# A change to a kernel

A Trainium2 kernel in Tile. Each change is traced through the code before it is run; then its result is given, and at the end why.

## The inputs

From the reference program:

~~~python
D_MODEL = 2048
BATCH = 1
SEQ = 256
DEPTH = 2
HEAD_DIM = 64
N_HEADS_A = D_MODEL // HEAD_DIM
N_KV_A = N_HEADS_A // 8
GROUP_A = N_HEADS_A // N_KV_A
N_HEADS_B = D_MODEL // HEAD_DIM
WINDOW = 128
BLOCK = 128
D_FF = 4 * D_MODEL
N_MIXERS = 2
N_A_LAYERS = (DEPTH + 1) // 2
N_B_LAYERS = DEPTH // 2
RMS_EPS = 1e-5
kernel_name = "hybrid_swa_sink_alibi_stickbreaking_sqrelu"
_drawn_inputs = setup_inputs
def setup_inputs(seed: int = 0) -> dict:
    key = jax.random.key(seed)
    ks = jax.random.split(key, 12)
    d = D_MODEL
    qkv_a = (N_HEADS_A + 2 * N_KV_A) * HEAD_DIM
    qkv_b = 3 * N_HEADS_B * HEAD_DIM
    x = jax.random.normal(ks[0], (BATCH, SEQ, d), jnp.float32)
    a_w_qkv = jax.random.normal(ks[1], (N_A_LAYERS, d, qkv_a), jnp.float32) * d ** -0.5
    a_w_o = jax.random.normal(ks[2], (N_A_LAYERS, N_HEADS_A * HEAD_DIM, d), jnp.float32) * (N_HEADS_A * HEAD_DIM) ** -0.5
    a_sinks = jax.random.normal(ks[3], (N_A_LAYERS, N_HEADS_A), jnp.float32) * 0.5
    b_w_qkv = jax.random.normal(ks[4], (N_B_LAYERS, d, qkv_b), jnp.float32) * d ** -0.5
    b_w_o = jax.random.normal(ks[5], (N_B_LAYERS, N_HEADS_B * HEAD_DIM, d), jnp.float32) * (N_HEADS_B * HEAD_DIM) ** -0.5
    norm_mix = 1.0 + 0.02 * jax.random.normal(ks[6], (DEPTH, d), jnp.float32)
    norm_mlp = 1.0 + 0.02 * jax.random.normal(ks[7], (DEPTH, d), jnp.float32)
    mlp_w_in = jax.random.normal(ks[8], (DEPTH, d, D_FF), jnp.float32) * d ** -0.5
    mlp_w_out = jax.random.normal(ks[9], (DEPTH, D_FF, d), jnp.float32) * D_FF ** -0.5
    final_norm = 1.0 + 0.02 * jax.random.normal(ks[10], (d,), jnp.float32)
    return {"x": x, "a_w_qkv": a_w_qkv, "a_w_o": a_w_o, "a_sinks": a_sinks,
            "b_w_qkv": b_w_qkv, "b_w_o": b_w_o, "norm_mix": norm_mix,
            "norm_mlp": norm_mlp, "mlp_w_in": mlp_w_in, "mlp_w_out": mlp_w_out,
            "final_norm": final_norm}
def setup_inputs(seed=0):
    import zlib
    import numpy as np
    out = dict(_drawn_inputs(seed))
    spreads = {}
    factors = {'norm_mix': 3.948, 'final_norm': 8.187, 'a_sinks': 5.729, 'norm_mlp': 3.301}
    for name, (base, spread) in spreads.items():
        noise = np.random.default_rng([zlib.crc32(name.encode()), seed]).standard_normal(out[name].shape)
        drawn = base * np.exp(spread * noise) if base else spread * noise
        out[name] = __import__('jax').numpy.asarray(drawn.astype(out[name].dtype))
    for name, factor in factors.items():
        out[name] = (out[name] * factor).astype(out[name].dtype)
    return out
~~~

## The kernel

This version passes the check below.

~~~python
import math
from collections import deque
from contextlib import ExitStack
import concourse.bass as bass
import concourse.tile as tile
from concourse import mybir
from concourse.masks import make_identity
from concourse._compat import with_exitstack
F32 = mybir.dt.float32
F32R = mybir.dt.float32r
AF = mybir.ActivationFunctionType
ALU = mybir.AluOpType
AX = mybir.AxisListType
ET = mybir.EngineType
P = 128
S = 256
D = 2048
HD = 64
NH = 32
NKV = 4
DFF = 8192
NDT = D // P
KC = 8
WC = 256
HALF = DFF // 2
EPS = 1e-5
BIG = 1e30
UK = 4
AHEAD = 4
PIECES = 1
RAWS = 3
class WeightStream:
    def __init__(self, nc, pool, specs):
        self.nc, self.pool, self.specs = nc, pool, specs
        self.raws, self.tiles, self.used, self.pieces, self.rest = [], [], 0, 0, None
        self.lead, self.place = 3, 0
    def transfers(self):
        if len(self.raws) < len(self.specs):
            raw = self.pool.tile([P, KC, WC], F32, name="wraw", bufs=RAWS)
            self.raws.append(raw)
            for place, src in self.specs[len(self.raws) - 1]:
                yield self.nc.sync.dma_start(out=place(raw), in_=src)
    def load(self):
        for _ in self.transfers():
            pass
    def split(self):
        nc = self.nc
        unit, piece = divmod(self.pieces, PIECES)
        if unit >= min(self.used + self.lead, len(self.specs) * KC // UK):
            return
        if piece == 0:
            self.tiles.append(self.pool.tile([P, 2, UK, WC], F32R, name="wsplit", bufs=AHEAD + 1))
        n = UK // PIECES
        c, t0 = divmod(unit * UK + piece * n, KC)
        raw, wt = self.raws[c][:, t0 : t0 + n], self.tiles[unit][:, :, piece * n : (piece + 1) * n]
        self.low()
        nc.scalar.copy(out=wt[:, 0], in_=raw)
        self.rest = raw, wt, t0 + n == KC
        self.pieces += 1
    def low(self):
        if self.rest:
            raw, wt, last = self.rest
            self.nc.vector.tensor_tensor(out=wt[:, 1], in0=raw, in1=wt[:, 0].bitcast(F32), op=ALU.subtract)
            self.rest = None
            if last:
                self.load()
    def tick(self):
        if self.place % 2 == 0:
            self.split()
        else:
            self.low()
        self.place += 1
    def next(self):
        self.used += 1
        self.place = 0
        while self.pieces < self.used * PIECES:
            self.split()
        if self.pieces == self.used * PIECES:
            self.low()
        return self.tiles[self.used - 1]
def plain(w, k0, c0):
    src = w[k0 * P : (k0 + KC) * P, c0 : c0 + WC].rearrange("(t p) c -> p t c", p=P)
    return [(lambda raw: raw, src)]
def in_parts(w, k0, c0):
    loads = []
    for t in range(0, KC, UK):
        src = w[(k0 + t) * P : (k0 + t + UK) * P, c0 : c0 + WC].rearrange("(t p) c -> p t c", p=P)
        loads.append((lambda raw, t=t: raw[:, t : t + UK], src))
    return loads
def query_pairs(w, k0, c0, c1):
    loads = []
    for u in range(2):
        for part, c in enumerate((c0, c1)):
            src = w[k0 * P : (k0 + KC) * P, c + u * HD : c + (u + 1) * HD].rearrange("(t p) c -> p t c", p=P)
            o = (2 * u + part) * HD
            loads.append((lambda raw, o=o: raw[:, :, o : o + HD], src))
    return loads
def paired_rows(w, gp, c0):
    loads = []
    for par in range(2):
        r0 = gp * 1024 + par * 512
        src = w[r0 : r0 + 512, c0 : c0 + WC].rearrange("(t d) c -> d t c", d=HD)
        loads.append((lambda raw, par=par: raw[par * HD : (par + 1) * HD], src))
    return loads
@with_exitstack
def trunk_kernel(ctx: ExitStack, tc, x, a_w_qkv, a_w_o, a_sinks, b_w_qkv, b_w_o, norm_mix, norm_mlp,
                 mlp_w_in, mlp_w_out, final_norm, out):
    nc = tc.nc
    x, out = x[0], out[0]
    wqa, woa, wqb, wob = a_w_qkv[0], a_w_o[0], b_w_qkv[0], b_w_o[0]
    halves = (0, KC)
    def columns(w):
        cs = range(0, D, WC)
        return [(k, c) for k in halves for c in cs[:2]] + [(k, c) for c in cs[2:] for k in halves]
    specs = [in_parts(wqa, 0, D), plain(wqa, KC, D)] + [plain(wqa, k, D + WC) for k in halves]
    for gp in range(2):
        for i in range(0, 8, 2):
            c0 = gp * 1024 + i * HD
            specs += [query_pairs(wqa, k, c0, c0 + 512) for k in halves]
    specs += [paired_rows(woa, k // KC, c0) for k, c0 in columns(woa)]
    def mlp_specs(l):
        r = []
        for hf in range(2):
            for c0 in range(hf * HALF, (hf + 1) * HALF, WC):
                r += [plain(mlp_w_in[l], k, c0) for k in halves]
            for c0 in range(0, D, WC):
                r += [plain(mlp_w_out[l], hf * 32 + k, c0) for k in range(0, 32, KC)]
        return r
    specs += mlp_specs(0)
    for c0 in range(0, D, WC):
        for base in (2 * D, D, 0):
            specs += [plain(wqb, k, base + c0) for k in halves]
    specs += [plain(wob, k, c0) for k, c0 in columns(wob)]
    specs += mlp_specs(1)
    const = ctx.enter_context(tc.tile_pool(name="const", bufs=1))
    stat = ctx.enter_context(tc.tile_pool(name="stat", bufs=1))
    wpool = ctx.enter_context(tc.tile_pool(name="wpool", bufs=3))
    psum = ctx.enter_context(tc.tile_pool(name="psum", bufs=1, space=bass.MemoryType.PSUM))
    ctx.enter_context(tc.manual_schedule(engines={ET.PE, ET.Activation, ET.DVE}))
    W = WeightStream(nc, wpool, specs)
    side = deque()
    def between():
        if side:
            for stage in side.popleft():
                stage()
        W.tick()
    def plan(*stages):
        for place, stage in stages:
            while len(side) <= place:
                side.append([])
            side[place].append(stage)
    def drain():
        while side:
            for stage in side.popleft():
                stage()
    def bank(tag, bufs):
        return psum.tile([P, 512], F32, name=tag, bufs=bufs)
    ident = const.tile([P, P], F32, name="ident")
    make_identity(nc, ident)
    ones = const.tile([P, P], F32, name="ones")
    nc.vector.memset(ones, 1.0)
    xT = const.tile([P, NDT, S], F32, name="xT")
    xg = const.tile([P, NDT, 2, S], F32R, name="xg")
    gains = const.tile([P, 5, NDT], F32, name="gains")
    def prep(gain, dts):
        g = [gains[:, gain, dt : dt + 1] for dt in dts]
        for n, dt in enumerate(dts):
            nc.scalar.activation(out=xg[:, dt, 0, :], in_=xT[:, dt, :], func=AF.Copy, scale=g[n])
        for n, dt in enumerate(dts):
            nc.vector.scalar_tensor_tensor(out=xg[:, dt, 1, :], in0=xT[:, dt, :], scalar=g[n],
                                           in1=xg[:, dt, 0, :].bitcast(F32), op0=ALU.mult, op1=ALU.subtract)
    def squares(dts, acc):
        sqs = [stat.tile([P, S], F32, name="sq", tag="ta", bufs=3) if dt else acc for dt in dts]
        def square():
            for sq, dt in zip(sqs, dts):
                nc.scalar.activation(out=sq, in_=xT[:, dt, :], func=AF.Square)
        def add():
            for sq, dt in zip(sqs, dts):
                if dt:
                    nc.vector.tensor_add(out=acc, in0=acc, in1=sq)
        plan((1, square), (2, add))
    def rsqrt(sums, n, name):
        v = stat.tile([P, n], F32, name=f"v{n}", tag="tb", bufs=3)
        nc.vector.tensor_scalar(out=v, in0=sums, scalar1=1.0 / D, scalar2=EPS, op0=ALU.mult, op1=ALU.add)
        s = stat.tile([P, n], F32, name=f"s{n}", tag="tb", bufs=3)
        nc.scalar.sqrt(s, v)
        nc.vector.reciprocal(out=s, in_=s)
        a = stat.tile([P, n], F32, name=f"a{n}", tag="tb", bufs=3)
        nc.vector.scalar_tensor_tensor(out=a, in0=s, scalar=-0.5, in1=s, op0=ALU.mult, op1=ALU.mult)
        nc.vector.tensor_mul(out=a, in0=a, in1=v)
        r = stat.tile([P, n], F32, name=name, bufs=2)
        nc.vector.scalar_tensor_tensor(out=r, in0=a, scalar=1.5, in1=s, op0=ALU.add, op1=ALU.mult)
        return r
    def row_scale(acc):
        b = bank("s", 4)
        nc.tensor.matmul(b[:, :S], lhsT=ones, rhs=acc, start=True, stop=True)
        return rsqrt(b[:, :S], S, "rbc")
    def col_scale(parts):
        b = bank("s", 4)
        for n, part in enumerate(parts):
            for tt in range(2):
                nc.tensor.matmul(b[:, 2 * tt : 2 * tt + 2], lhsT=part[:, tt * P : (tt + 1) * P], rhs=ones[:, :2],
                                 start=(n == tt == 0), stop=(n == len(parts) - 1 and tt == 1))
        return rsqrt(b[:, :4], 4, "rcol")
    def two_banks():
        return [bank("m", 4) for _ in range(2)]
    def chunk(banks, c, nk, act, one=False):
        for t in range(KC):
            kt = c * KC + t
            last = kt == nk - 1
            if t % UK == 0:
                wt = W.next()
            if one:
                for j in range(2):
                    wh, wl = [wt[:, u, t % UK, j * P : (j + 1) * P] for u in range(2)]
                    for n, (w, u) in enumerate(((wh, 0), (wh, 1), (wl, 0))):
                        nc.tensor.matmul(banks[j][:, :S], lhsT=w, rhs=act[:, kt, u, :], start=(kt == 0 and n == 0),
                                         stop=(last and n == 2))
            else:
                for u, cols in ((1, S), (0, 2 * S)):
                    for j in range(2):
                        nc.tensor.matmul(banks[j][:, :cols], lhsT=wt[:, u, t % UK, j * P : (j + 1) * P],
                                         rhs=act[:, kt, : cols // S, :], start=(kt == 0 and u == 1),
                                         stop=(last and u == 0), skip_group_check=True)
            between()
    def proj(nk, act, one=False):
        banks = two_banks()
        for c in range(nk // KC):
            chunk(banks, c, nk, act, one)
        return banks
    def proj_v(act):
        banks = two_banks()
        for kt in range(NDT):
            last = kt == NDT - 1
            if kt % UK == 0:
                wt = W.next()
            for u, cols in ((1, S), (0, 2 * S)):
                for tt in range(2):
                    nc.tensor.matmul(banks[tt][:, :cols], lhsT=act[:, kt, u, tt * P : (tt + 1) * P],
                                     rhs=wt[:, : cols // S, kt % UK, :], start=(kt == 0 and u == 1),
                                     stop=(last and u == 0), skip_group_check=True)
            between()
        return banks
    def summed(tmp, b, name="t"):
        low = stat.tile([P, S], F32, name="low", tag="ta", bufs=3)
        nc.scalar.copy(out=low, in_=b[:, S:])
        t = stat.tile([P, S], F32, name=name, tag="tb", bufs=3)
        nc.vector.tensor_add(out=t, in0=b[:, :S], in1=low)
        return t
    def split(hi, lo, src, wait=None):
        nc.scalar.copy(out=hi, in_=src)
        def low():
            nc.vector.tensor_tensor(out=lo, in0=src, in1=hi.bitcast(F32), op=ALU.subtract)
        if wait is None:
            low()
        else:
            plan((wait, low))
    def scaled(tmp, banks, r, name, one=False):
        ts = [b[:, :S] if one else summed(tmp, b) for b in banks]
        fs = [tmp.tile([P, S], F32, name=f"{name}f", bufs=2) for _ in ts]
        for f, t in zip(fs, ts):
            nc.vector.tensor_mul(out=f, in0=t, in1=r)
        hls = [tmp.tile([P, 2, S], F32R, name=f"{name}hl", bufs=2) for _ in ts]
        def parts():
            for f, hl in zip(fs, hls):
                split(hl[:, 0, :], hl[:, 1, :], f, 0)
        plan((0, parts))
        return list(zip(fs, hls))
    def residual(b, dt, one=False):
        if one:
            nc.vector.tensor_add(out=xT[:, dt, :], in0=b[:, :S], in1=xT[:, dt, :])
            return
        t = stat.tile([P, S], F32, name="res", tag="ta", bufs=3)
        nc.vector.tensor_add(out=t, in0=b[:, :S], in1=xT[:, dt, :])
        nc.vector.tensor_add(out=xT[:, dt, :], in0=b[:, S:], in1=t)
    def ended(banks, j, gain, acc):
        dts = (2 * j, 2 * j + 1)
        for b, dt in zip(banks, dts):
            residual(b, dt)
        prep(gain, dts)
        squares(dts, acc)
    def new_acc():
        return stat.tile([P, S], F32, name="acc", bufs=2)
    def pair_scores(qf, q, kf, k):
        heads = [(slice(hh * HD, (hh + 1) * HD), bank("s", 4)) for hh in range(2)]
        for n, (u, v) in enumerate(((0, 0), (1, 0), (0, 1))):
            for rows, b in heads:
                nc.tensor.matmul(b[:, :S], lhsT=q[rows, u, P:], rhs=k[rows, v, :], start=(n == 0), stop=(n == 2))
        for rows, b in heads:
            nc.tensor.matmul(b[:, S : S + P], lhsT=qf[rows, :P], rhs=kf[rows, :P], start=True, stop=True)
        return [b for _, b in heads]
    def transposed(p, hi, lo):
        b = bank("s", 4)
        for n, src in enumerate((p[:, S : S + P], p[:, 0:P], p[:, P:S])):
            nc.tensor.transpose(b[:, n * P : (n + 1) * P], src, ident)
        split(hi, lo, b[:, : 3 * P].rearrange("p (n q) -> p n q", n=3), 0)
    def out_proj(attnT, gain):
        acc = new_acc()
        first = [two_banks(), two_banks()]
        for c in range(2):
            for j in range(2):
                chunk(first[j], c, NDT, attnT)
                if c:
                    ended(first[j], j, gain, acc)
        for j in range(2, 8):
            ended(proj(NDT, attnT), j, gain, acc)
        return acc
    def rescale(acc, col=False):
        def row():
            scale["row"] = row_scale(acc)
        def column():
            scale["col"] = col_scale([acc])
        plan((9, row))
        if col:
            plan((10, column))
    def values_in(banks, vpad):
        rc = scale["col"]
        for tt, b in enumerate(banks):
            low = stat.tile([P, S], F32, name="low", tag="ta", bufs=3)
            nc.scalar.activation(out=low, in_=b[:, S:], func=AF.Copy, scale=rc[:, 2 * tt : 2 * tt + 1])
            vf = stat.tile([P, 2, 2, HD], F32, name="vf", tag="tb", bufs=3)
            nc.vector.scalar_tensor_tensor(out=vf.rearrange("p g u d -> p (g u d)"), in0=b[:, :S],
                                           scalar=rc[:, 2 * tt : 2 * tt + 1], in1=low, op0=ALU.mult, op1=ALU.add)
            plan((0, lambda tt=tt, vf=vf: split(vpad[:, 0, tt, :, 0::2, :], vpad[:, 1, tt, :, 0::2, :], vf, 0)))
    def query_scale():
        r8 = stat.tile([P, S], F32, name="r8")
        nc.vector.tensor_scalar_mul(out=r8, in0=scale["row"], scalar1=1.0 / math.sqrt(HD))
        return r8
    scale = {}
    with tc.tile_pool(name="attn_a", bufs=1) as tmp, ExitStack() as second:
        k = tmp.tile([P, 2, 2, S], F32R, name="ka")
        kf = tmp.tile([P, 2, S], F32, name="kfa")
        vpad = tmp.tile([P, 2, 2, 2, 3, HD], F32R, name="vpad")
        nc.gpsimd.memset(vpad.bitcast(F32), 0.0)
        sums = tmp.tile([P, 4], F32, name="sums")
        nc.gpsimd.memset(sums, 1.0)
        with tc.tile_pool(name="start", bufs=1) as start:
            xin = [start.tile([P, D], F32, name=f"xin{tt}") for tt in range(2)]
            norms = [norm_mix.rearrange("l (t p) -> (l t) p", p=P), norm_mlp.rearrange("l (t p) -> (l t) p", p=P),
                     final_norm.rearrange("(t p) -> t p", p=P)]
            grows = [start.tile([2 * NDT, P], F32, name="grow0"), start.tile([3 * NDT, P], F32, name="grow1")]
            first = W.transfers()
            for c0, c1 in ((0, 512), (512, 1024), (1024, D)):
                for tt in range(2):
                    nc.sync.dma_start(out=xin[tt][:, c0:c1], in_=x[tt * P : (tt + 1) * P, c0:c1])
                if c0 == 0:
                    nc.sync.dma_start(out=grows[0], in_=norms[0])
                next(first, None)
            nc.sync.dma_start(out=grows[1][: 2 * NDT], in_=norms[1])
            nc.sync.dma_start(out=grows[1][2 * NDT :], in_=norms[2])
            for _ in range(RAWS - 1):
                W.load()
            sinks = tmp.tile([P, NH], F32, name="sinks")
            nc.scalar.dma_start(out=sinks, in_=a_sinks.to_broadcast([P, NH]))
            nsinks = tmp.tile([P, NH], F32, name="nsinks")
            nc.gpsimd.tensor_scalar(out=nsinks, in0=sinks, scalar1=-1.0, scalar2=None, op0=ALU.mult)
            dist = tmp.tile([P, 3 * P], F32, name="dist")
            nc.gpsimd.iota(dist[:, :S], pattern=[[-1, S]], base=P, channel_multiplier=1,
                           allow_small_or_imprecise_dtypes=True)
            nc.gpsimd.affine_select(out=dist[:, :S], in_=dist[:, :S], pattern=[[-1, S]], compare_op=ALU.is_ge,
                                    fill=BIG, base=P, channel_multiplier=1)
            nc.gpsimd.affine_select(out=dist[:, :S], in_=dist[:, :S], pattern=[[1, S]], compare_op=ALU.is_gt,
                                    fill=BIG, base=0, channel_multiplier=-1)
            nc.gpsimd.tensor_copy(out=dist[:, S:], in_=dist[:, P:S])
            warm = start.tile([P, 1], F32, name="warm")
            nc.scalar.activation(out=warm, in_=ones[:, :1], func=AF.Copy)
            def gains_in(n):
                b = bank("s", 4)
                rows = grows[n].shape[0]
                nc.tensor.transpose(b[:, :rows], grows[n], ident[:rows, :rows])
                nc.vector.tensor_copy(out=gains[:, 2 * n : 2 * n + rows // NDT, :].rearrange("p l t -> p (l t)"),
                                      in_=b[:, :rows])
            def turn(dt):
                b = bank("s", 4)
                for tt in range(2):
                    nc.tensor.transpose(b[:, tt * P : (tt + 1) * P], xin[tt][:, dt * P : (dt + 1) * P], ident)
                g = gains[:, 0, dt : dt + 1]
                nc.scalar.activation(out=xg[:, dt, 0, :], in_=b[:, :S], func=AF.Copy, scale=g)
                if dt % 4 != 2:
                    nc.scalar.copy(out=xT[:, dt, :], in_=b[:, :S])
                def low():
                    nc.vector.scalar_tensor_tensor(out=xg[:, dt, 1, :], in0=b[:, :S], scalar=g,
                                                   in1=xg[:, dt, 0, :].bitcast(F32), op0=ALU.mult, op1=ALU.subtract)
                    if dt % 4 == 2:
                        nc.vector.tensor_copy(out=xT[:, dt, :], in_=b[:, :S])
                if dt < 4:
                    low()
                else:
                    plan((0, low))
            def token_squares(tt):
                junk = start.tile([P, D], F32, name="junk")
                nc.scalar.activation(out=junk, in_=xin[tt], func=AF.Square, accum_out=sums[:, 2 * tt : 2 * tt + 1])
            def token_scale():
                scale["col"] = rsqrt(sums, 4, "rcol")
            def spread():
                b = bank("s", 4)
                for tt in range(2):
                    diag = stat.tile([P, P], F32, name="diag", tag="tb", bufs=3)
                    nc.vector.tensor_scalar_mul(out=diag, in0=ident, scalar1=scale["col"][:, 2 * tt : 2 * tt + 1])
                    nc.tensor.matmul(b[:, tt * P : (tt + 1) * P], lhsT=ones, rhs=diag, start=(tt == 0), stop=(tt == 1))
                scale["row"] = stat.tile([P, S], F32, name="rbc", bufs=2)
                nc.scalar.copy(out=scale["row"], in_=b[:, :S])
            def keys_in():
                for gp, b in enumerate(keys):
                    t = summed(tmp, b)
                    nc.vector.tensor_mul(out=kf[:, gp, :], in0=t, in1=scale["row"])
                    plan((0, lambda gp=gp: split(k[:, gp, 0, :], k[:, gp, 1, :], kf[:, gp, :], 0)))
            gains_in(0)
            for dt in range(4):
                turn(dt)
            plan(*[(dt - 4, lambda dt=dt: turn(dt)) for dt in range(4, NDT)], (12, lambda: token_squares(0)))
            keys = proj(NDT, xg)
            W.lead = 3
            plan((5, lambda: token_squares(1)), (4, lambda: gains_in(1)), (6, token_scale), (12, spread), (12, keys_in))
            values_in(proj_v(xg), vpad)
            r8 = query_scale()
        attnT = second.enter_context(tc.tile_pool(name="attn_a_out", bufs=1)).tile([P, NDT, 2, S], F32R, name="attnT")
        def head_pair(gp, i, qf, q):
            heads = (gp * 16 + i, gp * 16 + 8 + i)
            st = {}
            blocks = (slice(0, S), slice(S, S + P))
            def scores():
                sc = st["sc"] = tmp.tile([P, 2, 3 * P], F32, name="sc", bufs=4)
                for hh, b in enumerate(pair_scores(qf, q, kf[:, gp, :], k[:, gp])):
                    nc.vector.scalar_tensor_tensor(out=sc[:, hh, :], in0=dist,
                                                   scalar=-(2.0 ** (-8.0 * (heads[hh] + 1) / NH)),
                                                   in1=b[:, : 3 * P], op0=ALU.mult, op1=ALU.add)
                mx = tmp.tile([P, 2, 3], F32, name="mx", bufs=2)
                nc.vector.tensor_reduce(out=mx, in_=sc.rearrange("p h (b k) -> p h b k", k=P), axis=AX.X, op=ALU.max)
                nc.vector.tensor_max(out=mx[:, :, 1], in0=mx[:, :, 0], in1=mx[:, :, 1])
                nm = st["nm"] = tmp.tile([P, 2, 2], F32, name="nm", bufs=4)
                es = st["es"] = tmp.tile([P, 2, 2], F32, name="es", bufs=4)
                snk = nsinks[:, heads[0] : heads[1] + 1 : 8].unsqueeze(2).to_broadcast([P, 2, 2])
                nc.vector.scalar_tensor_tensor(out=nm, in0=mx[:, :, 1:3], scalar=-1.0, in1=snk,
                                               op0=ALU.mult, op1=ALU.min)
                nc.vector.tensor_sub(out=es, in0=nm, in1=snk)
            def powers():
                sc, nm, es = st["sc"], st["nm"], st["es"]
                den = st["den"] = tmp.tile([P, 2, 2], F32, name="den", bufs=4)
                for hh in range(2):
                    for blk, cols in enumerate(blocks):
                        nc.scalar.activation(out=sc[:, hh, cols], in_=sc[:, hh, cols], func=AF.Exp,
                                             bias=nm[:, hh, blk : blk + 1], scale=1.0,
                                             accum_out=den[:, hh, blk : blk + 1])
                nc.scalar.activation(out=es, in_=es, func=AF.Exp)
            def total():
                den = st["den"]
                nc.vector.tensor_add(out=den, in0=den, in1=st["es"])
                nc.vector.reciprocal(out=den, in_=den)
            def normalise():
                sc, den = st["sc"], st["den"]
                for hh in range(2):
                    for blk, cols in enumerate(blocks):
                        nc.scalar.activation(out=sc[:, hh, cols], in_=sc[:, hh, cols], func=AF.Copy,
                                             scale=den[:, hh, blk : blk + 1])
            def turned(pTs, u, hh):
                transposed(st["sc"][:, hh, :], pTs[hh][:, 0, :, u, :], pTs[hh][:, 1, :, u, :])
            return (scores, powers, total, normalise), turned
        def values(pTs, gp, i):
            o = bank("s", 4)
            ops = []
            for hh in range(2):
                vs = [[vpad[:, part, kt, gp, hh : hh + 2, :] for kt in range(2)] for part in range(2)]
                ps = [pTs[hh][:, part].rearrange("p n u q -> p (n u q)") for part in range(2)]
                for v, p in ((0, 0), (0, 1), (1, 0)):
                    ops += [(o, vs[v][0], ps[p][:, : 2 * S]), (o[:, S:], vs[v][1], ps[p][:, 2 * S :])]
            ops[-2:] = ops[:-3:-1]
            for n, (out, v, p) in enumerate(ops):
                nc.tensor.matmul(out, lhsT=v, rhs=p, start=(n == 0), stop=(n == len(ops) - 1))
            hi, lo = [attnT[:, gp * 8 + i : gp * 8 + i + 2, part, :].rearrange("p u (n q) -> p u n q", n=2) for part in range(2)]
            split(hi, lo, o.rearrange("p (n u q) -> p u n q", n=2, u=2), 0)
        older = None
        for n in range(8):
            gp, i = n // 4, n % 4 * 2
            qs = scaled(tmp, proj(NDT, xg, True), r8, "q", True)
            pair = [head_pair(gp, i + u, *qs[u]) for u in range(2)]
            pTs = [tmp.tile([P, 2, 3, 2, P], F32R, name="pTa", bufs=2) for _ in range(2)]
            late = [lambda u=u, hh=hh, t=pair[u][1], pTs=pTs: t(pTs, u, hh) for u in range(2) for hh in range(2)]
            late.append(lambda pTs=pTs, gp=gp, i=i: values(pTs, gp, i))
            if older:
                plan(*zip((1, 1, 7, 8, 14) if n < 7 else (0, 3, 3, 6, 12), older))
            if n < 7:
                plan(*zip((2, 6, 7, 13), pair[0][0]), *zip((5, 9, 13, 14), pair[1][0]))
            else:
                plan(*zip((2, 3, 4, 6), pair[0][0]), *zip((3, 6, 8, 11), pair[1][0]), *zip((10, 12, 13, 13, 18), late))
            older = late
        W.lead = 2
        acc = out_proj(attnT, 2)
    def mlp(layer, next_gain, acc):
        W.lead = AHEAD
        rescale(acc)
        with tc.tile_pool(name=f"mlp{layer}", bufs=1) as tmp:
            h = tmp.tile([P, 32, 2, S], F32R, name="h")
            for hf in range(2):
                for j in range(16):
                    banks = proj(NDT, xg)
                    for u in range(2):
                        t = summed(tmp, banks[u])
                        nc.vector.scalar_tensor_tensor(out=t, in0=t, scalar=0.0, in1=scale["row"], op0=ALU.max, op1=ALU.mult)
                        sq = stat.tile([P, S], F32, name="hsq", tag="tb", bufs=3)
                        nc.scalar.activation(out=sq, in_=t, func=AF.Square)
                        split(h[:, 2 * j + u, 0, :], h[:, 2 * j + u, 1, :], sq)
                if hf == 1:
                    acc = new_acc()
                for j in range(8):
                    if next_gain == 4 and hf == 1 and j == 7:
                        return acc, h
                    banks = proj(32, h)
                    if hf == 0:
                        for u in range(2):
                            residual(banks[u], 2 * j + u)
                    elif next_gain < 4:
                        ended(banks, j, next_gain, acc)
                    else:
                        for u in range(2):
                            residual(banks[u], 2 * j + u)
                        squares((2 * j, 2 * j + 1), acc)
                        for u in range(2):
                            plan((4 + 2 * u, finish(2 * j + u)))
        return acc
    def finish(dt):
        g = stat.tile([P, S], F32, name="xgain", tag="tb", bufs=3)
        nc.scalar.activation(out=g, in_=xT[:, dt, :], func=AF.Copy, scale=gains[:, 4, dt : dt + 1])
        def turned():
            b = bank("s", 4)
            for tt in range(2):
                nc.tensor.transpose(b[:, tt * P : (tt + 1) * P], g[:, tt * P : (tt + 1) * P], ident)
            nc.scalar.copy(out=xT[:, dt, :], in_=b[:, :S])
        return turned
    acc = mlp(0, 1, acc)
    W.lead = 4
    rescale(acc, col=True)
    with tc.tile_pool(name="attn_b", bufs=1) as tmp:
        later = tmp.tile([P, 2, P], F32, name="later")
        nc.gpsimd.memset(later, 0.0)
        nc.gpsimd.affine_select(out=later, in_=later, pattern=[[0, 2], [-1, P]], compare_op=ALU.is_gt,
                                fill=-BIG, base=0, channel_multiplier=1)
        attnT = tmp.tile([P, NDT, 2, S], F32R, name="attnT")
        vpads = [tmp.tile([P, 2, 2, 2, 3, HD], F32R, name=f"vpad{n}") for n in range(2)]
        rest = tmp.tile([P, S + P + 2], F32, name="rest")
        nc.gpsimd.memset(rest, 1.0)
        for n in range(2):
            nc.gpsimd.memset(vpads[n].bitcast(F32), 0.0)
        def head_pair(j, u, kt, qt):
            st = {}
            def scores():
                for hh, b in enumerate(pair_scores(qt[0], qt[1], kt[0], kt[1])):
                    nc.vector.tensor_add(out=b[:, P : 3 * P], in0=b[:, P : 3 * P], in1=later.rearrange("p u k -> p (u k)"))
                    st[hh] = b
            def gates():
                for hh in range(2):
                    b = st[hh]
                    beta = tmp.tile([P, 3 * P], F32, name="beta", bufs=4)
                    nc.scalar.activation(out=beta, in_=b[:, : 3 * P], func=AF.Sigmoid)
                    keep = tmp.tile([P, 3 * P], F32, name="keep", bufs=4)
                    nc.scalar.activation(out=keep, in_=b[:, : 3 * P], func=AF.Sigmoid, scale=-1.0)
                    st[hh] = beta, keep
            def stick(hh):
                beta, keep = st[hh]
                for c0, n, o in ((0, S, 0), (S, P, S + 1)):
                    rev = keep[:, c0 : c0 + n][:, ::-1]
                    nc.vector.tensor_tensor_scan(out=rest[:, o : o + n][:, ::-1], data0=rev, data1=rev, initial=1.0,
                                                 op0=ALU.mult, op1=ALU.bypass)
                    nc.vector.tensor_mul(out=beta[:, c0 : c0 + n], in0=beta[:, c0 : c0 + n],
                                         in1=rest[:, o + 1 : o + 1 + n])
            def turned(hh):
                beta = st[hh][0]
                st[hh] = tmp.tile([P, 2, 3 * P], F32R, name="pT", bufs=4)
                transposed(beta, *[st[hh][:, part, :].rearrange("p (n q) -> p n q", n=3) for part in range(2)])
            def values():
                o = bank("s", 4)
                ov = o.rearrange("p (u q) -> p u q", u=2)
                for hh in range(2):
                    p = st[hh]
                    v = [[vpads[j % 2][:, part, kt, u, hh : hh + 2, :] for kt in range(2)] for part in range(2)]
                    nc.tensor.matmul(o, lhsT=v[0][0], rhs=p[:, :, 0:S], start=(hh == 0), stop=False)
                    nc.tensor.matmul(ov[:, :, P:], lhsT=v[0][1], rhs=p[:, :, S:], start=False, stop=False)
                    nc.tensor.matmul(o[:, :S], lhsT=v[1][0], rhs=p[:, 0, 0:S], start=False, stop=False)
                    nc.tensor.matmul(o[:, P:S], lhsT=v[1][1], rhs=p[:, 0, S:], start=False, stop=(hh == 1))
                low = stat.tile([P, S], F32, name="low", tag="ta", bufs=3)
                nc.scalar.copy(out=low, in_=o[:, S:])
                t = stat.tile([P, S], F32, name="values", tag="tb", bufs=3)
                plan((0, lambda: nc.vector.tensor_add(out=t, in0=o[:, :S], in1=low)),
                     (1, lambda: split(attnT[:, 2 * j + u, 0, :], attnT[:, 2 * j + u, 1, :], t, 0)))
            return scores, gates, lambda: stick(0), lambda: stick(1), lambda: turned(0), lambda: turned(1), values
        for j in range(8):
            vpad = vpads[j % 2]
            values_in(proj_v(xg), vpad)
            if j == 0:
                r, r8 = scale["row"], query_scale()
            ks = scaled(tmp, proj(NDT, xg), r, "k")
            qs = scaled(tmp, proj(NDT, xg), r8, "q")
            a, b = [head_pair(j, u, ks[u], qs[u]) for u in range(2)]
            if j < 7:
                plan(*zip((3, 5, 9, 10, 12, 13, 20), a), *zip((4, 9, 12, 12, 18, 20, 24), b))
            else:
                plan(*zip((3, 5, 5, 6, 11, 12, 16), a), *zip((3, 5, 7, 9, 15, 16, 18), b))
        acc = out_proj(attnT, 3)
    acc, h = mlp(1, 4, acc)
    banks = two_banks()
    for c in range(3):
        chunk(banks, c, 32, h, True)
    drain()
    wts = [W.next() for _ in range(KC // UK)]
    parts, turns = [acc], []
    for u, b in enumerate(banks):
        dt = NDT - 2 + u
        for t in range(KC):
            wh, wl = [wts[t // UK][:, n, t % UK, u * P : (u + 1) * P] for n in range(2)]
            for n, (w, v) in enumerate(((wh, 0), (wh, 1), (wl, 0))):
                nc.tensor.matmul(b[:, :S], lhsT=w, rhs=h[:, 3 * KC + t, v, :], start=False,
                                 stop=(t == KC - 1 and n == 2))
        residual(b, dt, True)
        sq = stat.tile([P, S], F32, name="sq", tag="ta", bufs=3)
        nc.scalar.activation(out=sq, in_=xT[:, dt, :], func=AF.Square)
        parts.append(sq)
        turns.append(finish(dt))
    rc = col_scale(parts)
    for turned in turns:
        turned()
    for tiles in (slice(0, 4), slice(4, NDT)):
        for tt in range(2):
            y = xT[:, tiles, tt * P : (tt + 1) * P]
            if tt:
                nc.scalar.activation(out=y, in_=y, func=AF.Copy, scale=rc[:, 2 * tt : 2 * tt + 1])
            else:
                nc.vector.tensor_scalar_mul(out=y, in0=y, scalar1=rc[:, 2 * tt : 2 * tt + 1])
            nc.sync.dma_start(out=out[tt * P : (tt + 1) * P].rearrange("t (d p) -> t d p", p=P)[:, tiles], in_=y)
_INS = ["x", "a_w_qkv", "a_w_o", "a_sinks", "b_w_qkv", "b_w_o", "norm_mix", "norm_mlp", "mlp_w_in", "mlp_w_out",
        "final_norm"]
_OUTS = [((1, S, D), "float32")]
def kernel(**inputs):
    import numpy as _np
    import concourse.bacc as _bacc
    import concourse.tile as _tile
    from concourse import mybir as _mybir
    from concourse.bass_utils import run_bass_kernel_spmd as _run
    nc = _bacc.Bacc("TRN2", target_bir_lowering=False, num_devices=1)
    arrays, args = {}, []
    for name in _INS:
        a = _np.ascontiguousarray(inputs[name])
        arrays[f"in_{name}_dram"] = a
        args.append(nc.dram_tensor(f"in_{name}_dram", a.shape, _mybir.dt.from_np(a.dtype), kind="ExternalInput").ap())
    for i, (shape, dtype) in enumerate(_OUTS):
        dt = _mybir.dt.from_np(_np.dtype(dtype))
        args.append(nc.dram_tensor(f"out_{i}_dram", shape, dt, kind="ExternalOutput").ap())
    with _tile.TileContext(nc) as tc:
        trunk_kernel(tc, *args)
    r = _run(nc, [arrays], core_ids=[0])
    got = tuple(r.results[0][f"out_{i}_dram"] for i in range(len(_OUTS)))
    return got[0]
~~~

## The check

Each version is built for the chip and then run in the instruction-level simulator with its race detector on. The run must end, and the outputs must be finite and agree with the reference within bounds. A version can fail by a data race, a semaphore race, a deadlock, NaN or inf, wrong values, a read of memory that it has not written, or a refusal by the build. The simulator fills memory that was never written with NaN and refuses most reads of bytes that still belong to an earlier tile. Tile gives a tile its slot at its first write; tiles of one tag take their slots in the order in which the code first writes them, while other ready work may be reordered; a deadlock over slots is found when the kernel is built.

## Change 1, to the kernel above

~~~diff
--- before.py
+++ after.py
@@ -205,9 +205,9 @@
     def two_banks():
         return [bank("m", 4) for _ in range(2)]
     def chunk(banks, c, nk, act, one=False):
+        begun = set()
         for t in range(KC):
             kt = c * KC + t
-            last = kt == nk - 1
             if t % UK == 0:
                 wt = W.next()
             if one:
@@ -215,13 +215,16 @@
                     wh, wl = [wt[:, u, t % UK, j * P : (j + 1) * P] for u in range(2)]
                     for n, (w, u) in enumerate(((wh, 0), (wh, 1), (wl, 0))):
                         nc.tensor.matmul(banks[j][:, :S], lhsT=w, rhs=act[:, kt, u, :], start=(kt == 0 and n == 0),
-                                         stop=(last and n == 2))
+                                         stop=(kt == nk - 1 and n == 2))
             else:
-                for u, cols in ((1, S), (0, 2 * S)):
-                    for j in range(2):
-                        nc.tensor.matmul(banks[j][:, :cols], lhsT=wt[:, u, t % UK, j * P : (j + 1) * P],
-                                         rhs=act[:, kt, : cols // S, :], start=(kt == 0 and u == 1),
-                                         stop=(last and u == 0), skip_group_check=True)
+                n = t % UK
+                for m in (2 * n, 2 * n + 1):
+                    r, short = m // UK, kt - n + m % UK
+                    for u, j, cols in ((1, r, S), (0, 1 - r, 2 * S)):
+                        nc.tensor.matmul(banks[j][:, :cols], lhsT=wt[:, u, short % UK, j * P : (j + 1) * P],
+                                         rhs=act[:, short, : cols // S, :], start=(j, kt < UK) not in begun and kt < UK,
+                                         stop=(kt - n + UK == nk and m == (2 * UK - 1 if j == 0 else UK - 1) and u == 0), skip_group_check=True)
+                        begun.add((j, kt < UK))
             between()
     def proj(nk, act, one=False):
         banks = two_banks()
~~~

### Trace

1. The diff, in order.
 - `begun = set()`: a Python set, new for each `chunk` call. It touches no memory.
 - `last` is removed, and the `one` path spells out `kt == nk - 1` in its stop flag.
 - The two-bank path is rewritten. Each trip now issues four matmuls for two values of `m`, with `r, short = m // UK, kt - n + m % UK`. It touches the "m" PSUM banks, the `wsplit` slice `short % UK`, `act[:, short]`, and the start and stop flags. `between()` still runs once a trip.

2. Coverage of a unit, with base = kt - n.
 - n=0 gives m=0,1: r=0, short base, base+1. n=1 gives m=2,3: r=0, short base+2, base+3. n=2 gives m=4,5: r=1, short base, base+1. n=3 gives m=6,7: r=1, short base+2, base+3.
 - With r=0, bank 0 takes the low weights (256 columns) and bank 1 the high weights (512 columns). With r=1 the banks swap.
 - Each bank therefore gets low and high weights for all four k tiles. Each trip still issues four matmuls, and no product is lost or doubled.

3. Do the start flags keep partial sums?
 - `(j, kt < UK) not in begun and kt < UK` parses as a conjunction.
 - In c=0, t=0, m=0, bank 0 starts with 256 columns and bank 1 with 512. Both keys are then in `begun`.
 - At kt=4..7 and in every c>0, `kt < UK` is false.
 - Bank 0 first receives its upper 256 columns at m=4 without start. The Trainium skill's PSUM page says a start clears the written bits of the whole bank in the written quadrants, and a clear bit makes the next matmul overwrite. The upper half is overwritten, then accumulated. Bank 1 has all its bits set from its first matmul. This closes.

4. Does an early stop lose work?
 - In the last unit bank 1 stops at m=3, then gets four low-weight matmuls at m=4..7 with stop false. Bank 0 stops at m=7, which is its last.
 - The PSUM page says that stop has no observable effect on hardware, and `skip_group_check=True` stands on these calls. The values are unaffected. What the check does with a stopped bank under that flag is not printed.

5. Are the weights ready for `short` ahead of `kt`?
 - `PIECES = 1`, so one `split()` copies all four k tiles of a unit.
 - `next()` loops until `self.pieces` reaches `self.used`, and issues `low()` when they are equal. If more pieces exist, the following `split` already issued that `low`.
 - All of `wt` is written before t=0 of its unit. The last read is still at n=3, before the next `next()`. This closes.

6. Is `act[:, short]` written when it is read up to two trips earlier than before? What counts is the order in which the code issues.
 - First caller, `keys = proj(NDT, xg)`: `turn(dt)` is planned at place dt-4 and its `low` one place later, so the low half is issued after trip dt-3.
 - Trip 5 reads 6 and 7; low 7 came after trip 4. Trip 9 reads 10 and 11; low 11 came after trip 8. Trip 13 reads 14 and 15; low 15 came after trip 12.
 - Each is one `between()` ahead of its read. This closes with no slack.

7. MLP and later `xg` callers: `ended` calls `prep(gain, dts)` inline, and the `h` splits have no `wait`, so they are issued inline. Both finish before the next `proj`. Closed.

8. `out_proj` of layer A. Trips 0-7 are `first[0]` with c=0, trips 8-15 `first[1]` with c=0, and trips 16-23 `first[0]` with c=1 (kt 8..15).
 - For n=7 `values` stands at place 18. `split(hi, lo, ..., 0)` issues the high halves of tiles 14 and 15 there and the low halves after trip 19.
 - The first read of tiles 14 and 15 is now at kt=13, trip 21. Tiles 12 and 13 come from the older pair at place 12, with low halves after trip 13, and are read at trip 20. Closed.

9. `out_proj` of layer B uses the same trip numbers, but its `values` chain is longer.
 - For j=7 the last places are 16 (`a`, tile 14) and 18 (`b`, tile 15).
 - `values` itself plans `(0, lambda: nc.vector.tensor_add(...))` and `(1, lambda: split(attnT[:, 2 * j + u, 0, :], ..., t, 0))`. `between` pops its list before running the stages, so place 0 means the next trip.
 - Tile 14: values after trip 16, add after 17, high half after 18, low half after 19.
 - Tile 15: values after trip 18, add after 19, high half after 20. `split` with wait 0 plans `low` again, so the low half comes after trip 21.

10. When does the new code first read tile 15 of this `attnT`?
 - Trip 21 is kt=13, c=1, n=1, m=2,3. For m=3, short = 13 - 1 + 3 = 15 and r=0.
 - The u=1 matmul into bank 0 reads `act[:, 15, :1]`, the high half, issued after trip 20.
 - The u=0 matmul into bank 1 has cols 512 and so reads `act[:, 15, :2]`, both halves. The low half is issued only in the `between()` that ends trip 21, after this matmul.
 - Formerly tile 15 was read at kt=15, trip 23, two trips after the low half was issued.

11. Could another writer have filled these bytes? Layer B's `attnT` is a new tile of pool `attn_b`, and only `split(attnT[:, 2 * j + u, 0, :], attnT[:, 2 * j + u, 1, :], t, 0)` writes it, once for each tile index. It is not memset, unlike `vpads` and `rest`. Could the queue lag or drain early? Before `out_proj` the j=7 `proj` for queries has run and the places count from trip 0; the j=6 stages end by place 24, inside the 48 trips of j=7. The numbers stand.

12. Tile can order only on writes already issued; at trip 21 the low half of tile 15 has none, so the later write merely waits for the read. The read takes bytes that this tile never wrote: NaN if fresh, or bytes of an earlier pool's tile.

13. Weighing: coverage, start flags, weights and the other callers hold. The fault in step 10 is fixed by issue order and met on every schedule. It should appear as a read of unwritten or foreign bytes in layer B's output projection; NaN in an output is the next likeliest form.

Verdict before the run: it reads memory that it has not written, or goes out of bounds (chance of passing: 4 in 100).

### Result

The version read memory that it had not written, or went out of bounds.

~~~text
RuntimeError: Attempt to read data for sbuf tensor attnT_9133 (id: 949) accessed memory that's potentially conflicting with
  - h_3136 (line 496, id: 316)
~~~

## Trying a fix

Step 10 found this, with step 12 giving the form: attnT_9133 (id: 949) is likely layer B's `attnT`, and h_3136 (id: 316) likely the earlier `h` whose bytes it took. Tile 15's low half must be issued by place 20, so its chain moves one place earlier.

~~~diff
--- before.py
+++ after.py
@@ -598,5 +598,5 @@
                 plan(*zip((3, 5, 9, 10, 12, 13, 20), a), *zip((4, 9, 12, 12, 18, 20, 24), b))
             else:
-                plan(*zip((3, 5, 5, 6, 11, 12, 16), a), *zip((3, 5, 7, 9, 15, 16, 18), b))
+                plan(*zip((3, 5, 5, 6, 11, 12, 16), a), *zip((3, 5, 7, 9, 14, 15, 17), b))
         acc = out_proj(attnT, 3)
     acc, h = mlp(1, 4, acc)
~~~

With `values` of `b` at 17, the add falls at 18, the high half at 19 and the low half at 20, before trip 21 reads tile 15. Moving only `values` would put it ahead of the low split of `turned(1)` in place 17, so both `turned` stages move too, and that split falls at 16. The four "s" banks and three slots of "ta" and "tb" appear sufficient. The remaining risk is the early stop. Chance of passing: 90 in 100.

The patched version passed the check.

The passing run confirms that tile 15's low half now comes in time and that the early stop and the start flags hold in the simulator, and the build that the slots of "s", "ta" and "tb" are sufficient; the patched version was not run on a chip. The patch cures the fault and keeps the whole regrouping, giving up one place between stages. The margin is nil, and the two `turned` moves were not tested apart from that of `values`.

## Why change 1 failed

The deciding rule, from the code and the message: a tile's bytes must be written in issue order before they are read. The first kernel met it because it read tile 15 only at kt=15, trip 23, after the low half issued at the end of trip 21.

A chip would be harmed too (not run): the matmul would multiply whatever those bytes held, and no wait could bring a write issued after it.

The trace in hindsight. The forecast of a read of unwritten or foreign bytes was right. Step 10 decided it, with steps 9 and 12.

Step 11 has one false number: "the j=6 stages end by place 24". `values` is at 24, but its add, high half and low half follow at 25, 26 and 27. That is still inside the 48 trips, so the conclusion stands.

The first result settles step 12's alternative: the bytes belonged to an earlier tile, `h`. The code makes layer A's `attnT` before any `h`, and the `h` of `mlp(1, 4, acc)` after layer B's `attnT`, so the message names layer B's `attnT` and the `h` of `mlp(0, 1, acc)`. Whether values were right up to there it does not show. The patched version keeps the new start and stop flags and the new order in every caller, and its outputs agreed with the reference, which bears out steps 2 to 8. What step 4 left open did no harm.

To carry over. When a change reorders a loop so that it reads operand tiles ahead of the trip index, recount every caller whose last tiles are produced by stages queued between the trips, including stages that plan further stages, and check each half against its first new read.
